# A change to a kernel

A Trainium2 kernel in Tile. Each change is traced through the code before it is run; then its result is given, and at the end why.

## The reference

~~~python
import jax, jax.numpy as jnp
from jax import lax
import numpy as np
D_MODEL = 1024
BATCH = 1
SEQ = 512
DEPTH = 2
N_A = DEPTH // 2
N_B = DEPTH - N_A
POOL_WINDOWS = (2, 4, 8, 16)
POOL_GROUPS = len(POOL_WINDOWS)
GC = D_MODEL // POOL_GROUPS
N_HEADS = 16
HEAD_DIM = D_MODEL // N_HEADS
D_FF = 4 * D_MODEL
Q_BLOCK = 128
EPS = 1e-6
kernel_name = "yoco_pool_stickbreak_trunk"
def rms_norm(x, g):
    xf = x.astype(jnp.float32)
    y = xf * lax.rsqrt(jnp.mean(xf * xf, axis=-1, keepdims=True) + EPS)
    return (y * g.astype(jnp.float32)).astype(x.dtype)
def pool_mixer(h, w_grp, scale):
    B, S, D = h.shape
    hf = h.astype(jnp.float32)
    cp = jnp.concatenate([jnp.zeros((B, 1, D), jnp.float32), lax.cumsum(hf, axis=1)], axis=1)
    pos = jnp.arange(S, dtype=jnp.int32)
    outs = []
    for g, w in enumerate(POOL_WINDOWS):
        sl = slice(g * GC, (g + 1) * GC)
        upper = cp[:, 1:, sl]
        lower = jnp.concatenate([jnp.zeros((B, w - 1, GC), jnp.float32), cp[:, :S + 1 - w, sl]], axis=1)
        count = jnp.minimum(pos + 1, w).astype(jnp.float32)[None, :, None]
        outs.append((upper - lower) / count - hf[:, :, sl])
    y = jnp.stack(outs, axis=2)
    y = jnp.einsum('bsgc,gcd->bsgd', y, w_grp.astype(jnp.float32)).reshape(B, S, D)
    return (y * scale.astype(jnp.float32)).astype(h.dtype)
def stick_breaking_attention(q, k, v):
    S = q.shape[2]
    inv_sqrt_d = 1.0 / float(np.sqrt(HEAD_DIM))
    outs = []
    for i in range(S // Q_BLOCK):
        kv_len = (i + 1) * Q_BLOCK
        q_blk = q[:, :, i * Q_BLOCK:kv_len]
        k_blk = k[:, :, :kv_len]
        v_blk = v[:, :, :kv_len]
        z = jnp.einsum('bhqd,bhkd->bhqk', q_blk, k_blk,
                       preferred_element_type=jnp.float32) * inv_sqrt_d
        t_idx = i * Q_BLOCK + jnp.arange(Q_BLOCK, dtype=jnp.int32)[:, None]
        s_idx = jnp.arange(kv_len, dtype=jnp.int32)[None, :]
        mask = s_idx < t_idx
        log1m = jnp.where(mask, -jax.nn.softplus(z), 0.0)
        excl = lax.cumsum(log1m, axis=3, reverse=True) - log1m
        a = jnp.where(mask, jnp.exp(jax.nn.log_sigmoid(z) + excl), 0.0)
        outs.append(jnp.einsum('bhqk,bhkd->bhqd', a, v_blk.astype(jnp.float32)))
    return jnp.concatenate(outs, axis=2).astype(q.dtype)
def sq_relu_mlp(h, w_up, w_down):
    u = jnp.matmul(h, w_up)
    return jnp.matmul(jnp.square(jax.nn.relu(u)), w_down)
def setup_inputs(seed: int = 0) -> dict:
    key = jax.random.key(seed)
    ks = jax.random.split(key, 16)
    D, HD = D_MODEL, N_HEADS * HEAD_DIM
    nrm = lambda k, shape, fan_in: jax.random.normal(k, shape, jnp.float32) * (fan_in ** -0.5)
    gain = lambda k, shape: 1.0 + 0.05 * jax.random.normal(k, shape, jnp.float32)
    return {
        "x": jax.random.normal(ks[0], (BATCH, SEQ, D), jnp.float32),
        "pool_w": nrm(ks[1], (N_A, POOL_GROUPS, GC, GC), GC),
        "pool_scale": 0.5 + jax.random.uniform(ks[2], (N_A, D), jnp.float32),
        "w_q": nrm(ks[3], (N_B, D, HD), D),
        "w_kv": nrm(ks[4], (D, 2 * HD), D),
        "kv_norm_g": gain(ks[5], (D,)),
        "w_o": nrm(ks[6], (N_B, HD, D), HD),
        "w_up": nrm(ks[7], (DEPTH, D, D_FF), D),
        "w_down": nrm(ks[8], (DEPTH, D_FF, D), D_FF),
        "mix_pre_g": gain(ks[9], (DEPTH, D)),
        "mix_post_g": gain(ks[10], (DEPTH, D)),
        "mlp_pre_g": gain(ks[11], (DEPTH, D)),
        "mlp_post_g": gain(ks[12], (DEPTH, D)),
    }
def reference(x, pool_w, pool_scale, w_q, w_kv, kv_norm_g, w_o, w_up, w_down,
              mix_pre_g, mix_post_g, mlp_pre_g, mlp_post_g):
    B, S, D = x.shape
    HD = N_HEADS * HEAD_DIM
    k = v = None
    for layer in range(DEPTH):
        h = rms_norm(x, mix_pre_g[layer])
        if layer < N_A:
            m = pool_mixer(h, pool_w[layer], pool_scale[layer])
        else:
            j = layer - N_A
            q = jnp.matmul(h, w_q[j]).reshape(B, S, N_HEADS, HEAD_DIM).transpose(0, 2, 1, 3)
            o = stick_breaking_attention(q, k, v)
            m = jnp.matmul(o.transpose(0, 2, 1, 3).reshape(B, S, HD), w_o[j])
        x = x + rms_norm(m, mix_post_g[layer])
        h = rms_norm(x, mlp_pre_g[layer])
        x = x + rms_norm(sq_relu_mlp(h, w_up[layer], w_down[layer]), mlp_post_g[layer])
        if layer == N_A - 1:
            kv = jnp.matmul(rms_norm(x, kv_norm_g), w_kv).reshape(B, S, 2, N_HEADS, HEAD_DIM)
            k = kv[:, :, 0].transpose(0, 2, 1, 3)
            v = kv[:, :, 1].transpose(0, 2, 1, 3)
    return x
_drawn_inputs = setup_inputs
def setup_inputs(seed=0):
    import zlib
    import numpy as np
    out = dict(_drawn_inputs(seed))
    spreads = {}
    factors = {}
    for name, (base, spread) in spreads.items():
        noise = np.random.default_rng([zlib.crc32(name.encode()), seed]).standard_normal(out[name].shape)
        drawn = base * np.exp(spread * noise) if base else spread * noise
        out[name] = __import__('jax').numpy.asarray(drawn.astype(out[name].dtype))
    for name, factor in factors.items():
        out[name] = (out[name] * factor).astype(out[name].dtype)
    return out
~~~

## The kernel

This version passes the check below.

~~~python
from contextlib import ExitStack
from functools import partial
import numpy as np
import concourse.bass as bass
import concourse.tile as tile
from concourse import mybir
from concourse._compat import with_exitstack
F32 = mybir.dt.float32
F32R = mybir.dt.float32r
U32 = mybir.dt.uint32
ACT = mybir.ActivationFunctionType
ALU = mybir.AluOpType
P = 128
D = 1024
S = 512
T = S // P
KC = D // P
FF = 4096
NJ = FF // P
GRP = 4
HEADS = 16
HD = 64
PAIRS = HEADS // 2
WINDOWS = (2, 4, 8, 16)
EPS = 1e-6
TS = [slice(t * P, (t + 1) * P) for t in range(T)]
NS = [slice(0, 512), slice(512, 1024)]
SEG = {3: (0, 512), 2: (512, 384), 1: (896, 256), 0: (1152, 128)}
NSEG = 1280
MIX_ORDER = [(w[0], int(w[1])) for w in "n0 n1 p0 p1 m0 n2 p2 m1 n3 p3 m2 t0 m3 t1".split()]
ON_POOL = {("up", 0, j) for j in range(4)}
ATT_ORDER = [
    (w[0], int(w[1]))
    for w in "V0 P0 S0 P1 M0 S1 P2 V1 M1 S2 P3 O0 M2 S3 P4 V2 M3 S4 P5 O1 M4 S5 P6 V3 M5 S6 P7 M6 S7 O2 M7 O3".split()
]
R_MIX_POST0, R_MLP_PRE0, R_MLP_POST0, R_MIX_POST1, R_MLP_PRE1, R_MLP_POST1, R_SCALE = range(7)
C_MIX_PRE0, C_KV, C_MIX_PRE1 = range(3)
@with_exitstack
def trunk(ctx, tc, x, consts, gcol, grow, pw, wup, wdn, wq, wk, wv, wo, out):
    nc = tc.nc
    pool = lambda name, bufs=1, **kw: ctx.enter_context(tc.tile_pool(name=name, bufs=bufs, **kw))
    keep = pool("keep")
    work = pool("work")
    wts = pool("wts")
    psum = pool("psum", 8, space=bass.MemoryType.PSUM)
    nc.scalar.preload_act_table_set("sigmoid_and_others")
    uid = [0]
    def name(s):
        uid[0] += 1
        return f"{s}{uid[0]}"
    def ps():
        return psum.tile([P, 512], F32, tag="ps", name=name("ps"))
    xt = [keep.tile([P, D], F32, tag=f"x{t}", name=f"x{t}") for t in range(T)]
    ident = keep.tile([P, P], F32, tag="ident", name="ident")
    gc = keep.tile([P, 3 * KC], F32, tag="gc", name="gc")
    nc.sync.dma_start(xt[0], x[TS[0], :])
    mhalf = keep.tile([P, 1], F32, tag="mhalf", name="mhalf")
    nc.vector.memset(mhalf, -0.5)
    def xn_tile():
        return work.tile([P, D], F32, tag="xn", bufs=3, name=name("xn"))
    def gain_row(r):
        t = work.tile([P, D], F32, tag="grow", bufs=2, name=name("grow"))
        nc.sync.dma_start(t, grow[r : r + 1, :].broadcast_to((P, D)))
        return t
    def weight(src, scaled=None, where=None, on=nc.vector):
        raw = wts.tile([P, D], F32, tag="raw", bufs=2, name=name("raw"))
        nc.sync.dma_start(raw, src)
        if scaled is not None:
            scaled(raw)
        from_pool, bufs = where or (wts, 4)
        hi = from_pool.tile([P, D], F32R, tag="whi", bufs=bufs, name=name("whi"))
        nc.scalar.copy(hi, raw)
        lo = from_pool.tile([P, D], F32R, tag="wlo", bufs=bufs, name=name("wlo"))
        on.tensor_tensor(out=lo, in0=raw, in1=hi.bitcast(F32), op=ALU.subtract)
        return hi, lo
    def gains(lo, n):
        def scaled(raw):
            v = raw.rearrange("p (k c) -> p k c", k=n)
            g = gc[:, lo : lo + n].rearrange("p (k o) -> p k o", o=1)
            nc.gpsimd.tensor_tensor(out=v, in0=v, in1=g.broadcast_to((P, n, D // n)), op=ALU.mult)
        return scaled
    queue, made, ahead, dn_pool = [], {}, 4, [None]
    def want(key, src, scaled=None):
        queue.append((key, src, scaled))
    def get(key):
        while key not in made or (
            queue and len(made) < ahead and (queue[0][0][0] != "dn" or dn_pool[0] is not None)
        ):
            k, src, scaled = queue.pop(0)
            on = nc.gpsimd if k in ON_POOL else nc.vector
            made[k] = weight(src, scaled, (dn_pool[0], 4) if k[0] == "dn" else None, on)
        return made.pop(key)
    for l in range(2):
        if l == 1:
            for what, i in ATT_ORDER:
                if what == "V":
                    for h in range(2):
                        want(("v", i, h), wv[i, h], gains(C_KV * KC + 4 * h, 4))
                elif what == "P":
                    want(("q", i), wq[i], gains(C_MIX_PRE1 * KC, KC))
                    want(("k", i), wk[i], gains(C_KV * KC, KC))
                elif what == "O":
                    for c in (2 * i, 2 * i + 1):
                        want(("o", c), wo[c])
        for j in range(GRP):
            want(("up", l, j), wup[l, j])
        for g in range(0, NJ, GRP):
            ups = [j for j in range(g + GRP, g + 2 * GRP) if j < NJ]
            for j in ups[:1]:
                want(("up", l, j), wup[l, j])
            for j in range(g, g + GRP):
                want(("dn", l, j), wdn[l, j])
            for j in ups[1:]:
                want(("up", l, j), wup[l, j])
    def split(src, hi, lo):
        nc.scalar.copy(hi, src)
        nc.vector.tensor_tensor(out=lo, in0=src, in1=hi.bitcast(F32), op=ALU.subtract)
    def rstd_of(t, halves, junk):
        st = keep.tile([P, 4], F32, tag=f"stat{t}", bufs=4, name=name("stat"))
        for n in range(2):
            nc.scalar.activation(
                junk[:, NS[n]], halves[n], ACT.Square, scale=D**-0.5, accum_out=st[:, n : n + 1]
            )
        nc.vector.tensor_scalar(
            out=st[:, 2:3], in0=st[:, 0:1], scalar1=st[:, 1:2], scalar2=EPS, op0=ALU.add, op1=ALU.add
        )
        nc.gpsimd.tensor_tensor(out=st[:, 3:4], in0=st[:, 2:3], in1=mhalf, op=ALU.pow)
        return st[:, 3:4]
    def halves_of(x):
        return [x[:, NS[n]] for n in range(2)]
    def mm3(dst, ah, al, bh, bl, start, stop):
        nc.tensor.matmul(dst, ah, bh, start=start, stop=False)
        nc.tensor.matmul(dst, ah, bl, start=False, stop=False)
        nc.tensor.matmul(dst, al, bh, start=False, stop=stop)
    xnh = keep.tile([P, KC, S], F32R, tag="xnh", name="xnh")
    xnl = keep.tile([P, KC, S], F32R, tag="xnl", name="xnl")
    def residual(t, y, scaled, gpost, junk):
        r = rstd_of(t, y, junk)
        for n in range(2):
            nc.vector.tensor_tensor(out=scaled[:, NS[n]], in0=y[n], in1=gpost[:, NS[n]], op=ALU.mult)
        for n in range(2):
            nc.vector.scalar_tensor_tensor(
                out=xt[t][:, NS[n]], in0=scaled[:, NS[n]], scalar=r, in1=xt[t][:, NS[n]],
                op0=ALU.mult, op1=ALU.add,
            )
    pending = {}
    def need(*tiles):
        for t in tiles:
            if t in pending:
                pending.pop(t)()
    def normed(t, gpre, xn):
        r = rstd_of(t, halves_of(xt[t]), xn)
        for n in range(2):
            if gpre is None:
                nc.vector.tensor_scalar(
                    out=xn[:, NS[n]], in0=xt[t][:, NS[n]], scalar1=r, scalar2=None, op0=ALU.mult
                )
            else:
                nc.vector.scalar_tensor_tensor(
                    out=xn[:, NS[n]], in0=xt[t][:, NS[n]], scalar=r, in1=gpre[:, NS[n]],
                    op0=ALU.mult, op1=ALU.mult,
                )
        def transposed():
            for h in range(2):
                pt = ps()
                for c in range(4):
                    nc.tensor.transpose(pt[:, TS[c]], xn[:, (4 * h + c) * P : (4 * h + c + 1) * P], ident)
                v = pt.rearrange("p (k c) -> p k c", k=4)
                split(v, xnh[:, 4 * h : 4 * h + 4, TS[t]], xnl[:, 4 * h : 4 * h + 4, TS[t]])
        pending[t] = transposed
    def contract(lhs, w, y, first, done):
        for t in range(T):
            for n in range(2):
                pd = ps()
                for c, ((lh, ll), (wh, wl)) in enumerate(zip(lhs, w)):
                    mm3(
                        pd, lh[:, TS[t]], ll[:, TS[t]], wh[:, NS[n]], wl[:, NS[n]],
                        c == 0, c == len(lhs) - 1,
                    )
                if first:
                    nc.scalar.copy(y[t][:, NS[n]], pd)
                else:
                    nc.vector.tensor_tensor(
                        out=y[t][:, NS[n]], in0=pd, in1=y[t][:, NS[n]], op=ALU.add
                    )
            if done is not None:
                done(t)
                need(t - 2)
    def y_tiles():
        return [work.tile([P, D], F32, tag=f"y{t}", name=name(f"y{t}")) for t in range(T)]
    def mlp(l, mp, done):
        dn_pool[0] = mp
        y = y_tiles()
        squares = []
        def up(j):
            pu = ps()
            up_block(pu, get(("up", l, j)), slice(0, S))
            squares.append(relu_squared(mp, pu))
        need(0, 1)
        first = [(ps(), get(("up", l, j))) for j in range(GRP)]
        for pu, w in first:
            up_block(pu, w, slice(0, S // 2))
        need(2, 3)
        for pu, w in first:
            up_block(pu, w, slice(S // 2, S))
            squares.append(relu_squared(mp, pu))
        for g in range(NJ // GRP):
            last = g == NJ // GRP - 1
            if not last:
                up((g + 1) * GRP)
            w = [get(("dn", l, g * GRP + j)) for j in range(GRP)]
            contract(squares[:GRP], w, y, g == 0, (lambda t: done(t, y[t])) if last else None)
            del squares[:GRP]
            if not last:
                for j in range(1, GRP):
                    up((g + 1) * GRP + j)
        dn_pool[0] = None
    def up_block(pu, w, cols):
        wh = w[0].rearrange("p (k c) -> p k c", k=KC)
        wl = w[1].rearrange("p (k c) -> p k c", k=KC)
        for k in range(KC):
            nc.tensor.matmul(pu[:, cols], wh[:, k, :], xnh[:, k, cols], start=k == 0, stop=False)
            nc.tensor.matmul(pu[:, cols], wh[:, k, :], xnl[:, k, cols], start=False, stop=False)
            nc.tensor.matmul(pu[:, cols], wl[:, k, :], xnh[:, k, cols], start=False, stop=k == KC - 1)
    def relu_squared(mp, pu):
        a = mp.tile([P, S], F32, tag="a", bufs=2, name=name("a"))
        nc.scalar.activation(a, pu, ACT.Relu)
        rf = mp.tile([P, S], F32, tag="rf", bufs=2, name=name("rf"))
        nc.vector.tensor_tensor(out=rf, in0=a, in1=a, op=ALU.mult)
        rh = mp.tile([P, S], F32R, tag="rh", bufs=6, name=name("rh"))
        rl = mp.tile([P, S], F32R, tag="rl", bufs=6, name=name("rl"))
        split(rf, rh, rl)
        return rh, rl
    with tc.tile_pool(name="mix0", bufs=1, reuse_waits="tile") as mp:
        cst = mp.tile([P, 12 * P], F32, tag="cst", name="cst")
        band = lambda kind, g: cst[:, (kind * 4 + g) * P : (kind * 4 + g + 1) * P]
        nc.sync.dma_start(cst, consts[:, P:])
        nc.sync.dma_start(xt[1], x[TS[1], :])
        nc.sync.dma_start(gc, gcol)
        scale = mp.tile([P, D], F32, tag="scale", name="scale")
        nc.sync.dma_start(scale, grow[R_SCALE : R_SCALE + 1, :].broadcast_to((P, D)))
        def pool_gains(i, raw):
            for b in range(4):
                k, g = C_MIX_PRE0 * KC + 4 * i + b, 2 * i + b // 2
                w = raw[:, b * 256 : (b + 1) * 256]
                nc.vector.scalar_tensor_tensor(
                    out=w, in0=w, scalar=gc[:, k : k + 1], in1=scale[:, g * 256 : (g + 1) * 256],
                    op0=ALU.mult, op1=ALU.mult,
                )
        wpool = [weight(pw[i], partial(pool_gains, i)) for i in range(2)]
        nc.sync.dma_start(ident, consts[:, :P])
        gpost = gain_row(R_MIX_POST0)
        nc.sync.dma_start(xt[2], x[TS[2], :])
        gpre = gain_row(R_MLP_PRE0)
        nc.sync.dma_start(xt[3], x[TS[3], :])
        xs, ys = {}, {}
        def scaled(t):
            xs[t] = mp.tile([P, D], F32, tag=f"xs{t}", name=f"xs{t}")
            r = rstd_of(t, halves_of(xt[t]), xs[t])
            nc.scalar.mul(xs[t], xt[t], r)
        def pooled(t):
            yh = mp.tile([P, D], F32R, tag="yh", bufs=2, name=f"yh{t}")
            yl = mp.tile([P, D], F32R, tag="yl", bufs=2, name=f"yl{t}")
            for h in range(2):
                py = ps()
                for c in range(4):
                    cb = 4 * h + c
                    cs = slice(cb * P, (cb + 1) * P)
                    nc.tensor.matmul(
                        py[:, TS[c]], xs[t][:, cs], band(0 if t == 0 else 1, cb // 2),
                        start=True, stop=t == 0,
                    )
                    if t:
                        nc.tensor.matmul(
                            py[:, TS[c]], xs[t - 1][:, cs], band(2, cb // 2), start=False, stop=True
                        )
                split(py, yh[:, NS[h]], yl[:, NS[h]])
            ys[t] = yh, yl
        def mixed(t):
            yh, yl = ys.pop(t)
            m = []
            for h in range(2):
                pm = ps()
                for g in (2 * h, 2 * h + 1):
                    wh, wl = wpool[h]
                    o = pm[:, (g % 2) * 256 : (g % 2) * 256 + 256]
                    for k in range(2):
                        cs = slice((2 * g + k) * P, (2 * g + k + 1) * P)
                        ws = slice(((g % 2) * 2 + k) * 256, ((g % 2) * 2 + k) * 256 + 256)
                        mm3(o, yh[:, cs], yl[:, cs], wh[:, ws], wl[:, ws], k == 0, k == 1)
                m.append(pm)
            xn = xn_tile()
            residual(t, m, mp.tile([P, D], F32, tag="m", bufs=2, name=f"m{t}"), gpost, xn)
            normed(t, gpre, xn)
        for step, t in MIX_ORDER:
            {"n": scaled, "p": pooled, "m": mixed, "t": need}[step](t)
    with tc.tile_pool(name="mlp0", bufs=1, reuse_waits="tile") as mp:
        gpost0 = gain_row(R_MLP_POST0)
        def done0(t, y):
            xn = xn_tile()
            residual(t, halves_of(y), y, gpost0, xn)
            normed(t, None, xn)
        mlp(0, mp, done0)
    with tc.tile_pool(name="att", bufs=1, reuse_waits="tile") as ap:
        gpost1 = gain_row(R_MIX_POST1)
        gpre1 = gain_row(R_MLP_PRE1)
        def values(u):
            w = [get(("v", u, h)) for h in range(2)]
            v = ap.tile([P, T, 4, 2, HD], F32R, tag="v", bufs=2, name=name("v"))
            for s in range(T):
                need(s)
                pv = ps()
                for k in range(KC):
                    c = slice((k % 4) * 256, (k % 4) * 256 + 256)
                    mm3(
                        pv[:, :256], xnh[:, k, TS[s]], xnl[:, k, TS[s]],
                        w[k // 4][0][:, c], w[k // 4][1][:, c], k == 0, k == KC - 1,
                    )
                pv4 = pv[:, :256].rearrange("p (h d) -> p h d", h=4)
                nc.scalar.copy(v[:, s, :, 0, :], pv4)
                nc.vector.tensor_tensor(
                    out=v[:, s, :, 1, :], in0=pv4, in1=v[:, s, :, 0, :].bitcast(F32), op=ALU.subtract
                )
            return v
        def project(key):
            w = get(key)
            pq = ps()
            up_block(pq, w, slice(0, S))
            return pq
        def qk_tile(tag):
            return ap.tile([P, S], F32R, tag=tag, name=name(tag))
        half = [slice(0, HD), slice(HD, P)]
        def queries_keys(p):
            pq = project(("q", p))
            qs, ks = [], []
            for a in range(2):
                q, own, other = qk_tile(f"q{a}"), half[a], half[1 - a]
                nc.scalar.copy(q[own, :], pq[own, :])
                nc.vector.tensor_tensor(
                    out=q[other, :], in0=pq[own, :], in1=q[own, :].bitcast(F32), op=ALU.subtract
                )
                qs.append(q)
            pk = project(("k", p))
            kl = qk_tile("kl")
            for a in range(2):
                k, own, other = qk_tile(f"k{a}"), half[a], half[1 - a]
                nc.scalar.copy(k[own, :], pk[own, :])
                nc.scalar.copy(k[other, :], pk[own, :])
                nc.vector.tensor_tensor(
                    out=kl[own, :], in0=pk[own, :], in1=k[own, :].bitcast(F32), op=ALU.subtract
                )
                ks.append(k)
            return qs, ks, kl
        def weights(qk, a):
            q, k, kl, own = qk[0][a], qk[1][a], qk[2], half[a]
            w = ap.tile([P, NSEG], F32, tag="w", bufs=2, name=name("w"))
            u = ap.tile([P, NSEG], F32, tag="u", bufs=2, name=name("u"))
            for tiles, at in (((3,), 0), ((2,), 512), ((1, 0), 896)):
                pz = ps()
                o = 0
                for i in tiles:
                    n = max(256, (i + 1) * P)
                    nc.tensor.matmul(pz[:, o : o + n], q[:, TS[i]], k[:, :n], start=True, stop=False)
                    nc.tensor.matmul(
                        pz[:, o : o + n], q[own, TS[i]], kl[own, :n], start=False, stop=True
                    )
                    o += n
                n = 512 if tiles == (3,) else 384
                nc.scalar.activation(u[:, at : at + n], pz[:, :n], ACT.Sigmoid, scale=-0.125)
                nc.scalar.activation(w[:, at : at + n], pz[:, :n], ACT.Sigmoid, scale=0.125)
                for i in tiles:
                    lo, n = SEG[i]
                    for m, fill in ((u, 1.0), (w, 0.0)):
                        d = m[:, lo + n - P : lo + n]
                        nc.gpsimd.affine_select(
                            out=d, in_=d, pattern=[[-1, P]], base=0, channel_multiplier=1,
                            compare_op=ALU.is_gt, fill=fill,
                        )
            for i in range(T - 1, -1, -1):
                lo, n = SEG[i]
                c = u[:, lo : lo + n][:, ::-1]
                nc.vector.tensor_tensor_scan(
                    out=c, data0=c, data1=c, initial=1.0, op0=ALU.mult, op1=ALU.min
                )
            nc.vector.tensor_tensor(
                out=w[:, : NSEG - 1], in0=w[:, : NSEG - 1], in1=u[:, 1:], op=ALU.mult
            )
            return w
        def transposed(w):
            parts = {}
            for tiles in ((0,), (1, 3), (2,)):
                pt = ps()
                c = 0
                hi = ap.tile([P, S], F32R, tag="ah", bufs=5, name=name("ah"))
                lo = ap.tile([P, S], F32R, tag="al", bufs=5, name=name("al"))
                for s in tiles:
                    parts[s] = hi, lo, c
                    for i in range(s, T):
                        at = SEG[i][0] + s * P
                        nc.tensor.transpose(pt[:, c : c + P], w[:, at : at + P], ident)
                        c += P
                split(pt[:, :c], hi[:, :c], lo[:, :c])
            return parts
        def mix(parts, v, h, o):
            po = ps()
            for s in range(T):
                c = parts[s][2]
                for n in range(2):
                    nc.tensor.matmul(
                        po[:, s * P :], v[:, s, h % 4].rearrange("p a d -> p (a d)"),
                        parts[s][n][:, c : c + S - s * P],
                        start=n == 0 and s == 0, stop=n == 1 and s == T - 1,
                    )
            own = half[h % 2]
            nc.scalar.copy(o[own, :], po[half[1], :])
            nc.vector.tensor_tensor(out=o[own, :], in0=po[half[0], :], in1=o[own, :], op=ALU.add)
        def mix_pair(p, ws, v):
            o = ap.tile([P, S], F32, tag="o", name=name("o"))
            parts = [transposed(w) for w in ws]
            for a in range(2):
                mix(parts[a], v, 2 * p + a, o)
            oh = ap.tile([P, S], F32R, tag="oh", bufs=3, name=name("oh"))
            ol = ap.tile([P, S], F32R, tag="ol", bufs=3, name=name("ol"))
            split(o, oh, ol)
            return oh, ol
        vs, os, y = {}, {}, y_tiles()
        def out_proj(u, done):
            w = [get(("o", 2 * u + c)) for c in range(2)]
            contract([os.pop(2 * u), os.pop(2 * u + 1)], w, y, u == 0, done)
        def done1(t):
            xn = xn_tile()
            residual(t, halves_of(y[t]), y[t], gpost1, xn)
            normed(t, gpre1, xn)
        ws = {}
        for what, i in ATT_ORDER:
            if what == "V":
                vs[i] = values(i)
            elif what == "P":
                ws[i] = queries_keys(i)
            elif what == "S":
                ws[i] = [weights(ws[i], a) for a in range(2)]
            elif what == "M":
                os[i] = mix_pair(i, ws.pop(i), vs[i // 2])
            else:
                out_proj(i, done1 if i == 3 else None)
    with tc.tile_pool(name="mlp1", bufs=1, reuse_waits="tile") as mp:
        gpost2 = gain_row(R_MLP_POST1)
        def done2(t, y):
            residual(t, halves_of(y), y, gpost2, xn_tile())
            nc.sync.dma_start(out[TS[t], :], xt[t])
        mlp(1, mp, done2)
def constants():
    s, t = np.arange(P)[:, None], np.arange(P)[None, :]
    eye = (s == t).astype(np.float32)
    first, later, before = [], [], []
    for w in WINDOWS:
        inside = ((s <= t) & (s > t - w)).astype(np.float32)
        first.append(inside / np.minimum(t + 1, w).astype(np.float32) - eye)
        later.append(inside / np.float32(w) - eye)
        before.append((s - P > t - w).astype(np.float32) / np.float32(w))
    return np.concatenate([eye, *first, *later, *before], axis=1).astype(np.float32)
def kernel(x, pool_w, pool_scale, w_q, w_kv, kv_norm_g, w_o, w_up, w_down,
           mix_pre_g, mix_post_g, mlp_pre_g, mlp_post_g):
    import concourse.bacc as bacc
    from concourse.bass_utils import run_bass_kernel_spmd
    a = {k: np.asarray(v) for k, v in locals().items() if not k.startswith(("bacc", "run"))}
    col = lambda g: g.reshape(KC, P).T
    blocks = lambda w, n: w.reshape(KC, P, -1, n).transpose(2, 1, 0, 3)
    wv = blocks(a["w_kv"][:, D:], 256).reshape(4, P, 2, D).transpose(0, 2, 1, 3)
    arrays = {
        "x": a["x"][0],
        "consts": constants(),
        "gcol": np.concatenate([col(a["mix_pre_g"][0]), col(a["kv_norm_g"]), col(a["mix_pre_g"][1])], 1),
        "grow": np.stack([
            a["mix_post_g"][0], a["mlp_pre_g"][0], a["mlp_post_g"][0],
            a["mix_post_g"][1], a["mlp_pre_g"][1], a["mlp_post_g"][1], a["pool_scale"][0],
        ]),
        "pw": a["pool_w"][0].reshape(2, 4, P, 256).transpose(0, 2, 1, 3).reshape(2, P, D),
        "wup": np.stack([blocks(w, P).reshape(NJ, P, D) for w in a["w_up"]]),
        "wdn": a["w_down"].reshape(2, NJ, P, D),
        "wq": blocks(a["w_q"][0], P).reshape(PAIRS, P, D),
        "wk": blocks(a["w_kv"][:, :D], P).reshape(PAIRS, P, D),
        "wv": wv,
        "wo": a["w_o"][0].reshape(PAIRS, P, D),
    }
    nc = bacc.Bacc("TRN2", target_bir_lowering=False, num_devices=1)
    given, args = {}, []
    for key, v in arrays.items():
        v = np.ascontiguousarray(v)
        given[f"in_{key}"] = v
        args.append(nc.dram_tensor(f"in_{key}", v.shape, mybir.dt.from_np(v.dtype), kind="ExternalInput").ap())
    args.append(nc.dram_tensor("out_0", (S, D), F32, kind="ExternalOutput").ap())
    with tile.TileContext(nc) as tc:
        trunk(tc, *args)
    r = run_bass_kernel_spmd(nc, [given], core_ids=[0])
    return np.asarray(r.results[0]["out_0"]).reshape(1, S, D)
~~~

## The check

Each version is built for the chip and then run in the instruction-level simulator with its race detector on. The run must end, and the outputs must be finite and agree with the reference within bounds. A version can fail by a data race, a semaphore race, a deadlock, NaN or inf, wrong values, a read of memory that it has not written, or a refusal by the build. The simulator fills memory that was never written with NaN and refuses most reads of bytes that still belong to an earlier tile. Tile gives a tile its slot at its first write; tiles of one tag take their slots in the order in which the code first writes them, while other ready work may be reordered; a deadlock over slots is found when the kernel is built. The race detector takes semaphore waits and drains, with what follows from them, as order. Queue order serves between TensorE's matmuls and transposes, except in the row-tile case below; on another engine it does not order a compute instruction's write after an earlier compute instruction's read, whatever the distance. It also counts as data races, when nothing orders them, two engines on one PSUM bank and 32-partition quadrant, reads included; two matmuls from different row tiles of one tiling mode into one bank and quadrant; and two Pool instructions in which different Q7 cores both read or both write the same 16 partitions, the cores being counted from each operand's start partition. A wait on an engine's compute instruction covers its earlier compute instructions. Most reads of SBUF or PSUM bytes last written under another tensor's name are refused, padding included.

## Change 1, to the kernel above

~~~diff
--- before.py
+++ after.py
@@ -30,8 +30,9 @@
 MIX_ORDER = [(w[0], int(w[1])) for w in "n0 n1 p0 p1 m0 n2 p2 m1 n3 p3 m2 t0 m3 t1".split()]
 ON_POOL = {("up", 0, j) for j in range(4)}
 ATT_ORDER = [
-    (w[0], int(w[1]))
-    for w in "V0 P0 S0 P1 M0 S1 P2 V1 M1 S2 P3 O0 M2 S3 P4 V2 M3 S4 P5 O1 M4 S5 P6 V3 M5 S6 P7 M6 S7 O2 M7 O3".split()
+    (w[0], int(w[1]), [int(c) for c in w[2:]])
+    for w in """V0012 P0 S0 V03 P1 T0 S1 A0 P2 V10123 T1 S2 A1 P3 O00123 T2 S3 A2 P4 V20123 T3 S4 A3
+    P5 T4 S5 A4 P6 V30123 T5 S6 A5 P7 T6 S7 A6 O1012 T7 O13 A7 E2""".split()
 ]
 R_MIX_POST0, R_MLP_PRE0, R_MLP_POST0, R_MIX_POST1, R_MLP_PRE1, R_MLP_POST1, R_SCALE = range(7)
 C_MIX_PRE0, C_KV, C_MIX_PRE1 = range(3)
@@ -92,15 +93,15 @@
         return made.pop(key)
     for l in range(2):
         if l == 1:
-            for what, i in ATT_ORDER:
-                if what == "V":
+            for what, i, part in ATT_ORDER:
+                if what == "V" and 0 in part:
                     for h in range(2):
                         want(("v", i, h), wv[i, h], gains(C_KV * KC + 4 * h, 4))
                 elif what == "P":
                     want(("q", i), wq[i], gains(C_MIX_PRE1 * KC, KC))
                     want(("k", i), wk[i], gains(C_KV * KC, KC))
-                elif what == "O":
-                    for c in (2 * i, 2 * i + 1):
+                elif what == "O" and 0 in part or what == "E":
+                    for c in range(2 * i, 2 * i + (2 if what == "O" else 4)):
                         want(("o", c), wo[c])
         for j in range(GRP):
             want(("up", l, j), wup[l, j])
@@ -134,10 +135,10 @@
         nc.tensor.matmul(dst, al, bh, start=False, stop=stop)
     xnh = keep.tile([P, KC, S], F32R, tag="xnh", name="xnh")
     xnl = keep.tile([P, KC, S], F32R, tag="xnl", name="xnl")
-    def residual(t, y, scaled, gpost, junk):
+    def residual(t, y, scaled, gpost, junk, on=nc.vector):
         r = rstd_of(t, y, junk)
         for n in range(2):
-            nc.vector.tensor_tensor(out=scaled[:, NS[n]], in0=y[n], in1=gpost[:, NS[n]], op=ALU.mult)
+            on.tensor_tensor(out=scaled[:, NS[n]], in0=y[n], in1=gpost[:, NS[n]], op=ALU.mult)
         for n in range(2):
             nc.vector.scalar_tensor_tensor(
                 out=xt[t][:, NS[n]], in0=scaled[:, NS[n]], scalar=r, in1=xt[t][:, NS[n]],
@@ -168,20 +169,24 @@
                 v = pt.rearrange("p (k c) -> p k c", k=4)
                 split(v, xnh[:, 4 * h : 4 * h + 4, TS[t]], xnl[:, 4 * h : 4 * h + 4, TS[t]])
         pending[t] = transposed
-    def contract(lhs, w, y, first, done):
-        for t in range(T):
+    def contract(lhs, w, y, first, done, tiles=range(T)):
+        last = len(lhs) - 1
+        for t in tiles:
+            pds = [ps(), ps()]
+            both = [(c, n) for n in range(2) for c in range(last + 1)]
+            if t == 0:
+                both.sort(key=lambda x: x[0] == last)
+            for c, n in both:
+                (lh, ll), (wh, wl) = lhs[c], w[c]
+                mm3(
+                    pds[n], lh[:, TS[t]], ll[:, TS[t]], wh[:, NS[n]], wl[:, NS[n]], c == 0, c == last
+                )
             for n in range(2):
-                pd = ps()
-                for c, ((lh, ll), (wh, wl)) in enumerate(zip(lhs, w)):
-                    mm3(
-                        pd, lh[:, TS[t]], ll[:, TS[t]], wh[:, NS[n]], wl[:, NS[n]],
-                        c == 0, c == len(lhs) - 1,
-                    )
                 if first:
-                    nc.scalar.copy(y[t][:, NS[n]], pd)
+                    nc.scalar.copy(y[t][:, NS[n]], pds[n])
                 else:
                     nc.vector.tensor_tensor(
-                        out=y[t][:, NS[n]], in0=pd, in1=y[t][:, NS[n]], op=ALU.add
+                        out=y[t][:, NS[n]], in0=pds[n], in1=y[t][:, NS[n]], op=ALU.add
                     )
             if done is not None:
                 done(t)
@@ -304,10 +309,12 @@
     with tc.tile_pool(name="att", bufs=1, reuse_waits="tile") as ap:
         gpost1 = gain_row(R_MIX_POST1)
         gpre1 = gain_row(R_MLP_PRE1)
-        def values(u):
-            w = [get(("v", u, h)) for h in range(2)]
-            v = ap.tile([P, T, 4, 2, HD], F32R, tag="v", bufs=2, name=name("v"))
-            for s in range(T):
+        def values(u, part):
+            if u not in vs:
+                w = [get(("v", u, h)) for h in range(2)]
+                vs[u] = w, ap.tile([P, T, 4, 2, HD], F32R, tag="v", bufs=2, name=name("v"))
+            w, v = vs[u]
+            for s in part:
                 need(s)
                 pv = ps()
                 for k in range(KC):
@@ -321,7 +328,6 @@
                 nc.vector.tensor_tensor(
                     out=v[:, s, :, 1, :], in0=pv4, in1=v[:, s, :, 0, :].bitcast(F32), op=ALU.subtract
                 )
-            return v
         def project(key):
             w = get(key)
             pq = ps()
@@ -414,35 +420,41 @@
             own = half[h % 2]
             nc.scalar.copy(o[own, :], po[half[1], :])
             nc.vector.tensor_tensor(out=o[own, :], in0=po[half[0], :], in1=o[own, :], op=ALU.add)
-        def mix_pair(p, ws, v):
+        def mix_pair(p, parts, v):
             o = ap.tile([P, S], F32, tag="o", name=name("o"))
-            parts = [transposed(w) for w in ws]
             for a in range(2):
                 mix(parts[a], v, 2 * p + a, o)
-            oh = ap.tile([P, S], F32R, tag="oh", bufs=3, name=name("oh"))
-            ol = ap.tile([P, S], F32R, tag="ol", bufs=3, name=name("ol"))
-            split(o, oh, ol)
-            return oh, ol
-        vs, os, y = {}, {}, y_tiles()
-        def out_proj(u, done):
-            w = [get(("o", 2 * u + c)) for c in range(2)]
-            contract([os.pop(2 * u), os.pop(2 * u + 1)], w, y, u == 0, done)
+            if p in (2, 3, 4):
+                both = work.tile([P, D], F32R, tag="xn", bufs=3, name=name("ohl"))
+            else:
+                both = ap.tile([P, D], F32R, tag="ohl", bufs=3, name=name("ohl"))
+            split(o, both[:, NS[0]], both[:, NS[1]])
+            return both[:, NS[0]], both[:, NS[1]]
+        vs, os, wos, y = {}, {}, {}, y_tiles()
+        def out_proj(u, n, tiles, done):
+            if u not in wos:
+                wos[u] = [get(("o", 2 * u + c)) for c in range(n)]
+            contract([os[2 * u + c] for c in range(n)], wos[u], y, u == 0, done, tiles)
         def done1(t):
             xn = xn_tile()
-            residual(t, halves_of(y[t]), y[t], gpost1, xn)
+            residual(t, halves_of(y[t]), y[t], gpost1, xn, nc.gpsimd)
             normed(t, gpre1, xn)
-        ws = {}
-        for what, i in ATT_ORDER:
+        qk, ws, parts = {}, {}, {}
+        for what, i, part in ATT_ORDER:
             if what == "V":
-                vs[i] = values(i)
+                values(i, part)
             elif what == "P":
-                ws[i] = queries_keys(i)
+                qk[i] = queries_keys(i)
             elif what == "S":
-                ws[i] = [weights(ws[i], a) for a in range(2)]
-            elif what == "M":
-                os[i] = mix_pair(i, ws.pop(i), vs[i // 2])
+                ws[i] = [weights(qk[i], a) for a in range(2)]
+            elif what == "T":
+                parts[i] = [transposed(w) for w in ws[i]]
+            elif what == "A":
+                os[i] = mix_pair(i, parts[i], vs[i // 2][1])
+            elif what == "O":
+                out_proj(i, 2, part, None)
             else:
-                out_proj(i, done1 if i == 3 else None)
+                out_proj(i, 4, range(T), done1)
     with tc.tile_pool(name="mlp1", bufs=1, reuse_waits="tile") as mp:
         gpost2 = gain_row(R_MLP_POST1)
         def done2(t, y):
~~~

### Trace

1. The diff, hunk by hunk.
 - `ATT_ORDER`: entries become (letter, index, list of tiles). V and O steps can be split over row tiles; M is split into T and A; O2 and O3 are merged into `E2`.
 - The `want` loop: `V` and `O` enqueue only when 0 is in `part`; `E` enqueues four `o` weights.
 - `residual`: a new `on` for the gain product.
 - `contract`: two PSUM tiles per row tile, a reordering at t = 0, and a `tiles` argument.
 - `values`: takes `part`, and keeps weights and `v` in `vs`.
 - `mix_pair`: takes ready `parts`; `oh`/`ol` become halves of one `ohl` tile, in tag `xn` of `work` for p = 2, 3, 4 and in `att` otherwise.
 - `out_proj`/`done1`: weights cached in `wos`; the gain product moves to `nc.gpsimd`.
 - The dispatch loop: dicts `qk`, `ws`, `parts`.

2. Parsing. `"V0012"` gives ("V", 0, [0,1,2]); `"V03"` gives ("V", 0, [3]); `"O1012"` gives ("O", 1, [0,1,2]); `"O13"` gives ("O", 1, [3]); `"E2"` gives ("E", 2, []). The start is thus V0 on tiles 0, 1, 2, then P0, S0, then V0 on tile 3.

3. Weight queue against gets. Does every `get` find its key in queue order? V0: v00, v01; then q0, k0, q1, k1, q2, k2, v1, q3, k3, o0, o1, q4, k4, v2, and so on. `V03` wants nothing and, as 0 is already in `vs`, gets nothing. `E2` wants o4 to o7 and `out_proj(2, 4, ...)` gets `2*2+c` = 4..7. The two orders agree.

4. Who fills `xnh`/`xnl` before the attention reads them? `normed` only registers `pending[t] = transposed`; the transposes and the `split` into `xnh[..., TS[t]]` are emitted when `need(t)` runs. In `mlp(0, ...)`, `need(0, 1)` and `need(2, 3)` at the start consume the entries left by mix0. The last group then calls `done0(t)` for t = 0..3, each setting `pending[t]` anew, followed by `need(t - 2)`: t = 2 emits tile 0, and t = 3 emits tile 1. On leaving mlp0, `pending` holds 2 and 3.

5. Attention, first trips. `values(0, [0,1,2])` runs `for s in part: need(s)`: 0 and 1 are done, and 2 is emitted. Tile 3 stays pending. Next, P0 runs `queries_keys(0)`, whose `project` does `up_block(pq, w, slice(0, S))`. That reads `xnh[:, k, cols]` and `xnl[:, k, cols]` with cols 0..511, tile 3's columns 384..511 included. Does anything on that path call `need(3)`? `project` has `get`, `ps`, `up_block`; `queries_keys` has copies and subtracts; neither calls it. `V03`, after S0, is the first call.

6. What do columns 384..511 hold at P0? The previous `split` into them came from mlp0's `need(2, 3)`: the layer-0 MLP input, normed with `gpre` from `R_MLP_PRE0`. The bytes are written, under the names `xnh`/`xnl`, and finite, so neither NaN nor the unwritten-read check speaks. Could Tile reorder the later `transposed(3)` before P0? The dependency is a write after those reads, so Tile keeps the write behind them; no race arises, and the old data is read deterministically.

7. Consequence. For pair 0 (heads 0 and 1), q and k of tokens 384..511 come from the hidden state before the layer-0 MLP residual. `weights` for i = 3 uses `q[:, TS[3]]` with k over 512 columns, all queries of tile 3 being stale and the last 128 keys too. Tiles 0..2 read only keys below 384 or masked ones, so they are right. P1 to P7 follow `V03` and are right; `values` for tile 3 is right because `need(3)` precedes it. Is the deviation small? The MLP residual added to x is an RMS-normalised vector with gain near 1, of the same order as x itself, so the stale q is only partly correlated with the right one. Two of sixteen heads for 128 of 512 rows are changed materially, which enters `w_o`, a post-norm of unit size, and the output. The kernel carries hi/lo splits for near-fp32 accuracy; an error of several percent or more in these rows is far outside such rounding.

8. `contract` next. At t = 0 the sort is stable on `c == last`, giving for four operands (0..2, n=0), (0..2, n=1), then c = 3 for both. Two groups are open at once, but in `pds[0]` and `pds[1]`, which are distinct tiles and so distinct banks. The Trainium skill's PSUM page says a `first_mm` clears only its own bank, so the partial sums survive. Each n starts at c = 0 and stops at c = last.

9. `ohl` in tag `xn`. At E2, os[4] holds one of three `xn` slots until contract's t = 3 matmuls. `done1(0)` and `done1(1)` take the other two; `done1(2)` needs one. Does that lock? Tile 0's transposes (`need(0)`, later in the code) wait on `xn` of tile 0 and a PSUM slot, not on `xn` of tile 2, so they can run and free a slot. Tile 3 gets one from os[4] or from `need(1)`. No cycle. The entries os[2] and os[3] are last read by `O13`, before E2.

10. `ah`/`al`, 5 slots for the six tiles per pair. The sixth split waits for `mix(parts[0])` in A. Between them stands S of the next pair, whose PSUM tiles are drained by ScalarE sigmoids; its `w` slots are freed by T's transposes, which do not need `ah`. The held `pt` takes one of 8 PSUM slots. No cycle shows.

11. Weight slots at E2: o4..o7 fill the four `whi`/`wlo` slots; prefetched `up` tiles wait for the contract, which depends on none of them. `O13` holds o2, o3 and waits on no later weight.

12. `residual` on Pool: `halves_of(y[t])`, `gpost1` and `scaled` = y[t] are all SBUF, so the rule that GpSimd cannot touch PSUM is met; mix0's call with PSUM `m` keeps the VectorE default. Space: 3 × 4 KiB of `ohl` replaces 2 × 3 × 2 KiB; no growth.

13. Weighing. Slots, banks and operands close. The certain fault on every schedule is P0 reading tile 3 of `xnh`/`xnl` before `need(3)`: finite, ordered and stale. The run should end with outputs of rows 384..511 off from the reference.

Verdict before the run: it gives wrong values (chance of passing: 3 in 100).

### Result

The version gave wrong values.

~~~text
output 0 (1, 512, 1024): relative error 3.150e-02 (under 2e-2 is asked for); farthest at (0, 456, 149): -0.9928028583526611 for -1.9317740201950073
~~~

## Trying a fix

Steps 5 to 7 found this fault: P0 projects all 512 columns before need(3). The farthest element, row 456, lies in tile 3 (rows 384 to 511), and the relative error 3.150e-02 against the limit 2e-2 fits two stale heads.

~~~diff
--- before.py
+++ after.py
@@ -330,4 +330,5 @@
                 )
         def project(key):
+            need(3)
             w = get(key)
             pq = ps()
~~~

P0 now emits the pending transposes and split of tile 3 before its first matmul reads columns 384 to 511; tile 2 was emitted by V0012, and later calls find nothing pending. V03 stays after S0. No tile is added; two PSUM tiles and the release of one xn tile merely come before pair 0, so a new slot cycle is unlikely. A second error of values hidden under the first is the remaining risk. Chance of passing: 93 in 100.

The patched version passed the check.

The pass confirms that the missing `need(3)` alone broke the check, and the patch cures that fault. It does not show the patched version on a chip, where it was not run. Split and later `V03` are kept; what is given up is emitting tile 3's transposes and `split` after P0 and S0. A `need(3)` at the head of `queries_keys` would serve as well.

## Why change 1 failed

The rule comes from the code: `normed` only registers a callback, so `need` must be called for a tile before any reader of its columns is emitted, and Tile orders only what is emitted. In the passing kernel the single `V0` looped over all four tiles before P0. A chip would be harmed too, since the emitted program itself reads old data; that is not run.

The trace in hindsight. Step 5 decided it, by finding no `need(3)` between `V0012` and P0; step 6 named the stale bytes.

Step 4 is false in one point: "`need(0, 1)` and `need(2, 3)` at the start consume the entries left by mix0". `MIX_ORDER` holds `t0` and `t1`, which already popped tiles 0 and 1; mix0 leaves only 2 and 3, so `need(0, 1)` does nothing. The finding is untouched.

Step 10 says that the S of the next pair stands between the sixth split and `mix(parts[0])`. That does not hold for pair 7, where `ATT_ORDER` has `T7 O13 A7` and there is no next S. Its conclusion is untouched, since `O13` needs no `ah` or `al` slot.

The patched version's pass, with only `need(3)` added, settles the doubts of steps 8 to 12 on `contract`, `xn`, `ah`/`al`, weight slots and the Pool product for the build and the simulator. Step 7's guess that the error would leave the bound is borne out; the message gives no figure for rows 384..511 alone.

To carry over. When a step that triggered deferred writes is split or moved later, check every reader emitted in between, including those that read the whole buffer and never call the trigger themselves.
